# A change to a kernel

A Trainium2 kernel in raw Bass. Each change is traced through the code before it is run; then its result is given, and at the end why.

## The inputs

From the reference program:

~~~python
D_MODEL = 1024
BATCH = 1
SEQ = 512
DEPTH = 2
GRID_W = 64
CTX_LEN = 256
N_MIXERS = 2
N_CONV_LAYERS = (DEPTH + 1) // 2
N_ATTN_LAYERS = DEPTH // 2
CONV_WIDTH = 31
HEAD_DIM = 64
N_HEADS = D_MODEL // HEAD_DIM
N_KV_HEADS = N_HEADS // 4
GQA_GROUP = N_HEADS // N_KV_HEADS
QKV_DIM = (N_HEADS + 2 * N_KV_HEADS) * HEAD_DIM
WINDOW = 128
BLOCK = 128
ROPE_BASE = 10000.0
D_FF = 2816
FFN_CONV_WIDTH = 3
EPS = 1e-6
NEG = -1e30
DEPTH_2 = 1
MIX_WIDTH = D_MODEL
ATTN_HEADS = 6
ATTN_KV_HEADS = 2
ATTN_GROUP = ATTN_HEADS // ATTN_KV_HEADS
ATTN_WIDTH = ATTN_HEADS * HEAD_DIM
ATTN_KV_WIDTH = ATTN_KV_HEADS * HEAD_DIM
BLOCK_Q = 128
N_BUCKETS = 32
MAX_EXACT = N_BUCKETS // 2
MAX_DISTANCE = WINDOW
RWKV_HEADS = 6
RWKV_HEAD_DIM = 64
RWKV_WIDTH = RWKV_HEADS * RWKV_HEAD_DIM
D_DECAY_LORA = 32
D_AAA_LORA = 32
D_MV_LORA = 16
D_GATE_LORA = 64
RWKV_SHIFT_COLS = 3 * RWKV_WIDTH + D_DECAY_LORA + D_AAA_LORA + D_GATE_LORA
MEM_TOKENS = 256
MEM_HEADS = 4
CONV_WIDTH_2 = 3
def setup_inputs(seed=0):
    out = dict(first_inputs(seed))
    for name, value in second_inputs(seed + 1).items():
        if name != "x":
            out[name + "_2"] = value
    return out
def setup_inputs(seed=0):
    import zlib
    import numpy as np
    out = dict(_drawn_inputs(seed))
    spreads = {}
    factors = {'norm1_g': 3.09,
     'conv_b_pw1': 8.0,
     'conv_b_dw': 4.605,
     'conv_ln_g': 2.749,
     'conv_ln_b': 7.936,
     'conv_b_pw2': 4.519,
     'attn_sink': 64.0,
     'ffn_b_dw': 4.151,
     'attn_q_norm_2': 5.678,
     'attn_k_norm_2': 5.225,
     'attn_sinks_2': 41.488,
     'rwkv_w2_2': 8.394,
     'rwkv_k_k_2': 26.946,
     'rwkv_ln_b_2': 33.91,
     'mem_norm_g_2': 6.989,
     'mem_q_norm_2': 8.0,
     'mem_k_norm_2': 8.0,
     'conv_b_2': 11.91,
     'rel_bias_2': 4.381,
     'rwkv_a2_2': 3.026,
     'rwkv_k_a_2': 4.545,
     'rwkv_ln_w_2': 6.387,
     'ffn_norm_g_2': 2.743}
    for name, (base, spread) in spreads.items():
        noise = np.random.default_rng([zlib.crc32(name.encode()), seed]).standard_normal(out[name].shape)
        drawn = base * np.exp(spread * noise) if base else spread * noise
        out[name] = jnp.asarray(drawn.astype(out[name].dtype))
    for name, factor in factors.items():
        out[name] = (out[name] * factor).astype(out[name].dtype)
    return out
~~~

## The kernel

This version passes the check below. Parts that the changes do not touch are left out, as marked.

~~~python
from contextlib import ExitStack
import concourse.bass as bass
from concourse import mybir
import numpy as np
P = 128
D = 1024
KD = D // P
SEQ = 512
CTX = 256
TOK = SEQ + CTX
DFF = 2816
FT = DFF // P
HALF = FT // 2
HD = 64
# ... lines 15 to 20 left out
KAPPA = float(np.exp(-0.5))
NEG = -1e30
F32 = mybir.dt.float32
F32R = mybir.dt.float32r
U32 = mybir.dt.uint32
ALU = mybir.AluOpType
# ... lines 27 to 32 stand in the diff
    ("c", 8), ("c_ctx", 8), ("ada_b", 96), ("norm1_g", 16), ("norm2_g", 16), ("final_g", 8),
    ("conv_b_pw1", 16), ("conv_w_dw", 8 * TAPS), ("conv_b_dw", 8), ("conv_ln_g", 8), ("conv_ln_b", 8),
    ("conv_b_pw2", 8), ("ffn_w_dw", 2 * 3 * 2 * FT), ("ffn_b_dw", 2 * 2 * FT),
    ("mix_norm_g_2", 8), ("mem_norm_g_2", 8), ("ffn_norm_g_2", 8), ("conv_w_2", 3 * 2 * FT),
# ... lines 37 to 68 left out
def constants():
# ... lines 70 to 84 left out
    inv = np.float32(10000.0) ** (-np.arange(n_freq, dtype=np.float32) / np.float32(n_freq))
    pos = np.arange(SEQ)
    row, col = (pos // 64).astype(np.float32), (pos % 64).astype(np.float32)
    ang = np.concatenate([row[None] * inv[:, None], col[None] * inv[:, None]], 0).astype(np.float32)
    cos, sin = np.tile(np.cos(ang), (4, 1)), np.tile(np.sin(ang), (4, 1))
    q, k = np.arange(P)[:, None], np.arange(P)[None]
    before = np.where(k >= q, 0.0, NEG).astype(np.float32)
    after = np.where(k <= q, 0.0, NEG).astype(np.float32)
    first = np.concatenate([rot, low, high, cos, sin, before, after], 1)
    anti = eye[:, ::-1].copy()
# ... lines 95 to 105 stand in the diff
    inside = (dist >= 0) & (dist < 128)
    dd = np.clip(dist, 0, 127)
    large = 16 + (np.log(np.maximum(dd, 1).astype(np.float32) / np.float32(16)) / np.float32(np.log(128 / 16))
                  * np.float32(16)).astype(np.int32)
    bucket = np.where(dd < 16, dd, np.minimum(large, 31))
    hot = np.zeros((P, 384), np.float32)
# ... lines 112 to 115 left out
class Program:
    def __init__(self, nc, ctx, A):
# ... lines 118 to 124 left out
        def at(name, offset, shape, dt=F32):
# ... lines 126 to 153 left out
        self.one = at("one", region(32), [8])
# ... lines 155 to 198 left out
        def nxt(name, shape, dt=F32):
            nonlocal o
            t = at(name, o, shape, dt)
            o += int(np.prod(shape)) * 4
            return t
# ... lines 204 to 229 left out
        self.k2_hi = nxt("k2_hi", [2, SEQ], F32R)
        self.fr2 = nxt("fr2", [2 * P], F32R)
        assert o <= r_g + 2 * 640 * 4
        o = r_g + 2 * 640 * 4
        self.pj_r = at("pj_r", o, [17, SEQ], F32R)
# ... lines 235 to 241 stand in the diff
        self.w0b = nxt("w0b", [384])
        r_av = o
        self.av = nxt("av", [3, SEQ])
        assert o <= r_g + 2 * HALF * TOK * 4, o - r_g
        o = r_av
        self.hot = nxt("hot", [384])
        self.rr = nxt("rr", [384])
        self.relb = nxt("relb", [8])
        self.tz = at("tz", r_s + 13312, [6, 2 * P])
        o = r_s
        self.sig = nxt("sig", [4, 384])
        self.ex = nxt("ex", [3, SEQ])
        self.dd = nxt("dd", [2, SEQ])
        self.hq = nxt("hq", [2, SEQ])
        o = r_s
        self.m4 = nxt("m4", [2, 6, 512])
# ... lines 258 to 265 stand in the diff
        o = r_mkv
        self.x0 = nxt("x0", [384])
# ... lines 268 to 274 stand in the diff
        self.ps = ctx.enter_context(nc.psum_tensor("ps", [P, 4096], F32))
    def sem(self, name, counting=True):
        return self.ctx.enter_context(self.nc.semaphore(name))
    def pair(self, n, lo=0, hi=TOK):
        return self.ps[:, n * 1024 + lo:n * 1024 + hi]
# ... lines 280 to 297 left out
def build_in(nc, ctx, A, out, stop):
    M = Program(nc, ctx, A)
    sem = M.sem
    ident, ones, head1 = M.kb[:, 0:P], M.kb[:, P:2 * P], M.kb[:, 2 * P:3 * P]
# ... lines 302 to 445 left out
    def high(act, name, it, u):
# ... lines 447 to 457 left out
        act.activation(M.w_hi[:, slot, 0:K * P], M.raw[:, slot, 0:K * P], ACT.Copy).then_inc(hi_ready, 1)
# ... lines 459 to 469 left out
    def tile_products(pe, name, u, t0, tn, k):
        K, q0 = ROWS_OF[name], Q0[name]
        slot, pair = (q0 + u) % 2, PW1_PAIR[u] if name == "pw1" else (q0 + u) % 4
        hi, lo = moved(name)
# ... lines 474 to 488 left out
        for n, (t0, tn) in enumerate(segs):
# ... lines 490 to 496 left out
        for step in range(KD + LAG):
# ... lines 498 to 531 left out
    def start_sp(sp):
# ... lines 533 to 551 left out
        sp.dma_start(M.sinks[:, 0:16], A["attn_sink"][0:1, :].to_broadcast([P, 16])).then_inc(s_cst, 16)
        sp.dma_start(M.sinks[:, 16:22], A["attn_sinks_2"][0:1, :].to_broadcast([P, 6])).then_inc(s_cst, 16)
# ... lines 554 to 558 left out
    def ada_first_load(eng, tiles):
        for n in tiles:
            eng.dma_start(M.ada_first[n], ada_src[:, 0, :, n * 256:(n + 1) * 256]).then_inc(s_ada[n], 16)
# ... lines 562 to 617 left out
    def start_act(act):
        for k in range(KD):
            act.wait_ge(start_t, done(k + 1))
            act.activation(M.h[:, k, :], M.pair(k % 3), ACT.Copy).then_inc(start_c, 1)
        for n, bank in enumerate(PRM_BANKS):
# ... lines 623 to 639 left out
        at = mods_at(g) + n % 4 // 2 * P
# ... lines 641 to 660 left out
    def group_act(act, g, layer, column):
# ... lines 662 to 665 left out
        act.activation(rows_, M.ps[:, mods_at(g):mods_at(g) + 256], ACT.Copy).then_inc(mod_rows, 1)
        act.wait_ge(mod_rows, done(g + 1))
        at = layer * 6 * D + column
# ... lines 669 to 750 left out
    def norm_source(eng, name, k):
        if name == "ln":
            eng.wait_ge(cv_cent, done(k + 1))
            return M.cv[:, k, 0:TOK]
        if name == "n10":
            eng.wait_ge(start_c, done(k + 1))
        else:
            eng.wait_ge(h_ready, done(H[NORM_H[name]] - 8 + k + 1))
# ... lines 759 to 767 left out
        for t0, tn in (BOTH if w == TOK else LAT):
# ... lines 769 to 784 left out
    def add_square_dve(dve, name, k):
# ... lines 786 to 791 left out
        dve.tensor_tensor(M.n_t[:, 0, 0:w], M.n_sq[:, k % 2, 0:w], M.n_t[:, 0, 0:w], ALU.add).then_inc(sq_used, 1)
    def early_act(act, stream, m):
        if stream in EARLY and m:
            square_act(act, EARLY[stream], m - 1)
        if stream == "down11":
            if m < KD:
                act.wait_ge(mem_t, done(m + 1))
                act.activation(M.h[:, m, SEQ:TOK], M.pair(m % 4, SEQ, SEQ + CTX), ACT.Copy).then_inc(mem_ready, 1)
# ... lines 800 to 825 left out
    def parts_act(act, X, k):
        t0, t1 = X.cols
# ... lines 828 to 836 left out
        act.activation(X.hi[:, k, :], M.h[:, k, t0:t1], ACT.Identity, scale=X.gain(k), bias=0.0).then_inc(X.high, 1)
        if k >= 2:
            act.wait_ge(X.sum, done(k - 1))
        for n, g in enumerate(X.squares):
            dst = M.n_sq if k else M.n_t
            ins = act.activation(dst[:, n, t0:t1], M.h[:, k, t0:t1], ACT.Square, scale=g(k) if g else 1.0)
        ins.then_inc(X.sq, 1)
    def parts_dve(dve, X, k):
        t0, t1 = X.cols
        dve.wait_ge(X.high, done(k + 1))
        dve.scalar_tensor_tensor(out=X.lo[:, k, :], in0=M.h[:, k, t0:t1], scalar=X.gain(k),
                                 in1=X.hi[:, k, :].bitcast(F32), op0=ALU.mult, op1=ALU.subtract).then_inc(X.x, 1)
# ... lines 849 to 853 left out
        for n in range(len(X.squares)):
            ins = dve.tensor_tensor(M.n_t[:, n, t0:t1], M.n_sq[:, n, t0:t1], M.n_t[:, n, t0:t1], ALU.add)
        ins.then_inc(X.sum, 1)
# ... lines 857 to 883 left out
    def mix_stats_dve(dve):
# ... lines 885 to 887 left out
        dve.tensor_tensor(M.rt0[:, :], odd(3), M.rt0[:, :], ALU.add).then_inc(mix_t, 1)
# ... lines 889 to 901 left out
    def norm_act(act, name):
# ... lines 903 to 915 left out
        for k in range(KD):
# ... lines 917 to 923 left out
            for s, t0, t1 in norm_segs(name):
                scale, shift = scale_of(name, k, s)
                ins = act.activation(dst[:, t0:t1], M.n_t[:, k % 2, t0:t1], fn, scale=scale, bias=shift)
            act.drain()
            act.activation(M.x_hi[:, k, 0:w], M.n_y[:, k % 2, 0:w], ACT.Copy).then_inc(y_ready, 1)
# ... lines 929 to 948 left out
    def prime(eng, sems):
        for s_ in sems:
            eng.drain().then_inc(s_, LEAD)
# ... lines 952 to 984 left out
    M.rows_out_t = rows_out
# ... lines 986 to 990 left out
    DVE_TAPS = TAPS - PE_TAPS
    NEXT_AT = 18
    def pw1_dve(dve):
        q0 = Q0["pw1"]
        cw = COL["conv_w_dw"]
        def gated(j):
            dve.wait_ge(tile_done, done(q0 + 2 * j + 2))
            dve.wait_ge(gate_ready, done(j + 1))
            for t0, t1, at in ((0, SEQ, VLAT), (SEQ, TOK, VCTX)):
                ins = dve.scalar_tensor_tensor(out=M.vp[:, j, at:at + t1 - t0], in0=M.pair(j % 2, t0, t1),
                                               scalar=M.col("conv_b_pw1", j), in1=M.gate[:, j % 2, t0:t1],
                                               op0=ALU.add, op1=ALU.mult)
            ins.then_inc(v_ready, 1)
        dve.wait_ge(zero_ready, done(3))
        gated(0)
        for j in range(8):
            dve.wait_ge(v_ready, done(j + 1))
            dve.wait_ge(pe_taps, done(j + 1))
            for i in range(DVE_TAPS):
# ... lines 1010 to 1012 left out
                for n, (t0, t1, at) in enumerate(((0, SEQ, VLAT), (SEQ, TOK, VCTX))):
# ... lines 1014 to 1016 left out
                    step = 2 * (DVE_TAPS * j + i) + n
                    if i:
                        dve.wait_ge(tap_done, done(step - 1))
# ... lines 1020 to 1051 left out
        for t0, t1, half in ((0, 384, 0), (384, SEQ, 1), (SEQ, TOK, 1)):
# ... lines 1053 to 1055 left out
        for t0, tn in BOTH:
# ... lines 1057 to 1059 left out
    def diag_pool(pool, j):
        if j >= 2:
            pool.wait_ge(pe_taps, done(j - 1))
        for tap in range(PE_TAPS):
            c = COL["conv_w_dw"] + tap * 8 + j
            ins = pool.tensor_scalar(M.diag[j % 2][tap], ident, M.prm[:, c:c + 1], None, ALU.mult)
        ins.then_inc(diag_ready, 1)
    def cv_sum_pool(pool, j):
# ... lines 1068 to 1072 left out
        if j == 1:
            pool.tensor_tensor(M.cv_sum, halves(0), halves(1), ALU.add).then_inc(cv_sum, 1)
            return
        pool.wait_ge(cv_sum, done(j - 1))
        pool.tensor_tensor(M.cv_sum, M.cv_sum, halves(j), ALU.add).then_inc(cv_sum, 1)
# ... lines 1078 to 1086 left out
    def mean_dve(dve):
        pair = Q0["pw2"] % 4
        dve.wait_ge(mu_ready, done(1))
        for k in range(KD):
            dve.scalar_tensor_tensor(out=M.cv[:, k, :], in0=M.pair(pair), scalar=-1.0 / D, in1=M.cv[:, k, :],
                                     op0=ALU.mult, op1=ALU.add).then_inc(cv_cent, 1)
    def pw2_act(act):
        q0 = Q0["pw2"]
        for m in range(8):
            high(act, "pw2", m // 4, m % 4)
            act.wait_ge(tile_done, done(q0 + m + 1))
            for s, (t0, tn) in enumerate(BOTH):
                o = M.pair((q0 + m) % 4, t0, t0 + tn)
                ins = act.activation(o, o, ACT.Identity, scale=M.mods[:, 16 + m, s:s + 1],
                                     bias=M.b2g1[:, s, m:m + 1])
            ins.then_inc(f_res, 1)
            early_act(act, "pw2", m)
        early_act(act, "pw2", 8)
    def pw2_dve(dve):
        q0 = Q0["pw2"]
        for m in range(8):
            dve.wait_ge(f_res, done(m + 1))
            dve.tensor_tensor(M.h[:, m, :], M.pair((q0 + m) % 4), M.h[:, m, :], ALU.add).then_inc(evac, 1)
# ... lines 1110 to 1120 left out
    def up_act(act, b, hf, w):
# ... lines 1122 to 1124 left out
        for it, u in chunks(act, 2 * HALF):
# ... lines 1126 to 1135 left out
            for t, pr, dst in ((0, pa, M.f_a), (1, pb, M.f_b)):
                ins = act.activation(dst[:, slot, 0:w], M.pair(pr, 0, w), ACT.Identity,
                                     scale=ffn_cols(b, zero_tap, t, hf, j), bias=ffn_cols(b, None, t, hf, j))
            ins.then_inc(mid_ready, 1)
# ... lines 1140 to 1143 left out
            act.activation(g_hi[:, bass.ds(j, 1), 0:w], M.pair(pb, 0, w), ACT.Copy).then_inc(ghi_ready, 1)
    def up_dve(dve, b, hf, w):
# ... lines 1146 to 1149 left out
        for it, u in chunks(dve, 2 * HALF):
            if b == 2:
                o = M.pair((q0 + u) % 4, 0, w)
                dve.wait_ge(tile_done, done(q0 + 4 * it + u + 1))
                ins = dve.tensor_tensor(o, o, M.rt[:, :], ALU.mult)
                if u % 2:
                    ins.then_inc(scaled, 1)
# ... lines 1157 to 1162 left out
            for n, tap in enumerate(t for t in range(3) if SHIFTS[b][t]):
# ... lines 1164 to 1166 left out
                for t, pr, dst in ((0, pa, M.f_a), (1, pb, M.f_b)):
                    for t0, t1 in segs:
                        o0, o1 = (t0 - sh, t1) if sh < 0 else (t0, t1 - sh)
                        ins = dve.scalar_tensor_tensor(
# ... lines 1171 to 1173 left out
            ins.then_inc(taps_ready, 1)
# ... lines 1175 to 1239 left out
    def att_pe(pe, X):
# ... lines 1241 to 1248 left out
        def turn(u):
            x = X.units[u]
            pe.wait_ge(att_n, done(X.u0 + u + 1))
            for m, (k0, nk, _) in enumerate(x.parts):
                j = X.piece[u] + m
                if j >= 3:
                    eng, count = X.pieces[j - 3]
# ... lines 1256 to 1285 left out
    def bring_out(eng, copy, X, u, which, turned, brought):
        x, g = X.units[u], X.group_of[u]
        for m, (k0, nk, by) in enumerate(x.parts):
# ... lines 1289 to 1291 left out
            eng.wait_ge(turned, done(X.t0 + j + 1))
            if g >= 2:
                eng.wait_ge(att_o, done(X.g0 + g - 1))
# ... lines 1295 to 1297 left out
    def att_dve(dve, X):
# ... lines 1299 to 1312 left out
        def low(g):
            grp = X.groups[g]
            dve.wait_ge(att_h, done(X.g0 + g + 1))
            dve.tensor_tensor(grp.lo, grp.acc, grp.hi.bitcast(F32), ALU.subtract).then_inc(att_x, 1)
# ... lines 1317 to 1325 left out
    def att_act(act, X):
        n_u = len(X.units)
        def exps(u):
            x, b = X.units[u], u % 4
            act.wait_ge(att_m, done(X.u0 + u + 1))
            if u >= 3:
                act.wait_ge(att_t, done(X.t0 + X.turned[u - 3]))
# ... lines 1333 to 1337 left out
        def high_part(g):
            grp = X.groups[g]
            act.wait_ge(att_o, done(X.g0 + g + 1))
            act.activation(grp.hi, grp.acc, ACT.Copy).then_inc(att_h, 1)
# ... lines 1342 to 1353 left out
    def qkv_act(act):
        q0 = Q0["qkv"]
        def split(n):
            act.wait_ge(q_sum, done(n + 1))
            act.activation(M.q2[0:HD, n, 0, :], rope_ps(n)[0:HD, :], ACT.Copy)
            act.activation(M.q2[HD:P, n, 1, :], rope_ps(n)[HD:P, :], ACT.Copy).then_inc(q_hi, 1)
        for n in range(12):
# ... lines 1361 to 1363 left out
            if n < 8:
                if n >= 4:
                    act.wait_ge(q_sum, done(n - 3))
                act.activation(M.qs[:, n % 4, :], M.pair(pr, 0, SEQ), ACT.Copy).then_inc(evac, 1)
            else:
                dst = (M.k_ if n < 10 else M.v_)[:, n % 2, :]
                act.activation(dst, M.pair(pr), ACT.Copy).then_inc(evac, 1)
# ... lines 1371 to 1403 left out
    def qkv_dve(dve):
# ... lines 1405 to 1410 left out
        for n, x in enumerate(rope_tiles()):
# ... lines 1412 to 1416 left out
            if n < 8:
                dve.tensor_tensor(rope_ps(n), rope_ps(n), M.gate[:, n % 2, 0:SEQ], ALU.add).then_inc(q_sum, 1)
            else:
                dve.tensor_tensor(x, rope_ps(n), M.gate[:, n % 2, 0:SEQ], ALU.add).then_inc(rope_c, 1)
# ... lines 1421 to 1450 left out
    def prep_act(act):
        for g in range(4):
            act.wait_ge(turn_t, done(g + 1 + g // 2))
            act.activation(M.k_hi[:, g, :], M.pair(DUP_PAIR[g]), ACT.Copy).then_inc(turn_c, 1)
# ... lines 1455 to 1463 left out
    def groups1():
        eye_r, ones_r = M.fr[:, 0:P], M.fr[:, P:2 * P]
        before, after = M.fr[:, 2 * P:3 * P], M.fr[:, 3 * P:4 * P]
        out_ = []
        for g in range(4):
            for i in range(4):
                lo, hi = max(i - 1, 0), min(i + 1, 3)
                nb = (hi - lo + 1) * P
                nk = CTX + nb
                heads = []
# ... lines 1474 to 1510 left out
    def wo_dve(dve):
        q0 = Q0["wo"]
        for m in range(8):
            dve.wait_ge(tile_done, done(q0 + m + 1))
            o = M.h[:, m, 0:SEQ]
            dve.scalar_tensor_tensor(out=o, in0=M.pair((q0 + m) % 4, 0, SEQ), scalar=M.mods[:, 48 + 16 + m, 0:1],
                                     in1=o, op0=ALU.mult, op1=ALU.add).then_inc(evac, 1)
# ... lines 1518 to 1520 left out
    class Steps:
        def __init__(self, name, names):
            self.sem, self.names, self.next = sem(name), names, 0
        def after(self, eng, name):
            eng.wait_ge(self.sem, done(self.names.index(name) + 1))
        def mark(self, ins, name):
            assert self.names[self.next] == name, (self.names[self.next], name)
            self.next += 1
            ins.then_inc(self.sem, 1)
# ... lines 1530 to 1583 stand in the diff
        act.wait_ge(g_ready, done(4 * HALF))
        act.dma_start(M.ks[:, :], A["k_second"]).then_inc(s_k2, 16)
        act.dma_start(M.lw[0:32, :], A["rwkv_w2_2"][0]).then_inc(s_k2, 16)
        act.dma_start(M.lw[32:64, :], A["rwkv_a2_2"][0]).then_inc(s_k2, 16)
        act.dma_start(M.lw[64:128, :], A["rwkv_g2_2"][0]).then_inc(s_k2, 16)
        act.dma_start(M.w0b[:, :], A["rwkv_w0_2"][0:1, :].to_broadcast([P, 384])).then_inc(s_k2, 16)
# ... lines 1590 to 1643 left out
        V_S.mark(dve.scalar_tensor_tensor(out=x if i in (3, 6, 7) else odd(r, w), in0=x, scalar=M.col(gain),
                                          in1=odd(r, w), op0=ALU.mult, op1=ALU.mult), f"head{i}")
# ... lines 1646 to 1711 left out
    BIAS_BANK = (0, 1, 3)
    def w_in_act(act):
# ... lines 1714 to 1717 left out
        for p in range(17):
# ... lines 1719 to 1736 left out
            if p == 9:
                T_S.after(act, "mkd")
                for b in (0, 1):
                    ins = act.activation(M.x_hi[:, 2 * b:2 * b + 2, SEQ:TOK], halves(odd(b)), ACT.Copy)
# ... lines 1741 to 1746 left out
            if p == 12:
# ... lines 1748 to 1751 left out
                for g in (0, 1):
                    ins = act.activation(M.k2_hi[:, g, :], odd(g), ACT.Copy)
# ... lines 1754 to 1759 left out
            if p == 15:
                T_S.after(act, "bias")
                for n in range(3):
                    ins = act.activation(M.bias[:, 2 * n:2 * n + 2, :], halves(odd(BIAS_BANK[n])), ACT.Copy,
                                         scale=1.0 / SCALE)
                S_S.mark(ins, "bhi")
    def w_in_dve(dve):
# ... lines 1767 to 1781 left out
        for p in range(17):
# ... lines 1783 to 1801 left out
            if p == 10:
                S_S.after(dve, "mkhi")
                for b in (0, 1):
                    ins = dve.tensor_tensor(M.x_lo[:, 2 * b:2 * b + 2, SEQ:TOK], halves(odd(b)),
# ... lines 1806 to 1810 left out
            if p == 13:
                S_S.after(dve, "khi")
                for g in (0, 1):
                    ins = dve.tensor_tensor(M.k2_lo[g][:, :], odd(g), M.k2_hi[:, g, :].bitcast(F32), ALU.subtract)
                V_S.mark(ins, "klo")
            if p == 16:
                S_S.after(dve, "bhi")
                for n in range(3):
                    ins = dve.scalar_tensor_tensor(out=M.bias_lo[:, 2 * n:2 * n + 2, :], in0=halves(odd(BIAS_BANK[n])),
# ... lines 1820 to 1823 left out
    def groups2():
        out_ = []
        for i in range(4):
            lo = max(i - 1, 0)
            nb = (i - lo + 1) * P
            heads = []
# ... lines 1830 to 1855 left out
        for hh in range(4):
            rows_ = slice(HD * (hh % 2), HD * (hh % 2) + HD)
            heads = []
# ... lines 1859 to 1873 left out
    r_t = [M.pj[:, 5 + c, :] for c in C3]
    k_t = [M.pj[:, 8 + c, :] for c in C3]
# ... lines 1876 to 1878 left out
    kk_t = [M.pj[:, 3, :], M.pj[:, 4, :], M.pj[:, 15, :]]
    a_t = [M.av[:, c, :] for c in C3]
# ... lines 1881 to 1925 left out
    def rw_pre_act(act):
# ... lines 1927 to 1950 left out
        def exps(c):
# ... lines 1952 to 1954 left out
            for n in N4:
# ... lines 1956 to 1959 left out
                ins = act.activation(M.ex[:, 2, t], sums(c)[:, n, 0, :], ACT.Exp, scale=KAPPA, bias=minus)
# ... lines 1961 to 2009 left out
    def by_parity(hh):
        at = (6 + hh % 2) * 512 + (hh // 2) * HD
        return M.ps[:, at:at + HD]
    def bank(b, n=384, at=0):
        return M.ps[:, b * 512 + at:b * 512 + at + n]
    def heads(ap, h=3):
        return ap.rearrange("p (h x) -> p h x", h=h)
    def of_parity(ap, p):
        return ap.rearrange("p (c a x) -> p a c x", c=3, a=2)[:, p, :, :]
    STATE_AT = 256
# ... lines 2020 to 2065 stand in the diff
            if q_ == 0:
                if n:
                    V_S.after(pe, f"yn{n - 1}")
            else:
                S_S.after(pe, f"tok{q_ - 2}{n}" if q_ == 2 else f"yt{n - 1}") if q_ == 2 or n else None
# ... lines 2071 to 2097 stand in the diff
            for c in C3:
                for hh in (2 * c, 2 * c + 1):
                    pe.matmul(place(hh), M.tok[:, 0, hh * HD:(hh + 1) * HD], M.u[:, hh * HD:(hh + 1) * HD],
                              start=True, stop=False, skip_group_check=True)
                for hh in (2 * c, 2 * c + 1):
                    mm = pe.matmul(place(hh), M.tok[:, 1, hh * HD:(hh + 1) * HD], M.tok[:, 2, hh * HD:(hh + 1) * HD],
# ... lines 2104 to 2110 stand in the diff
                    pe.matmul(by_parity(hh), M.m4[:, n % 2, hh, 3 * P:4 * P], M.tok[:, 2, hh * HD:(hh + 1) * HD],
                              start=True, stop=False)
                for hh in (2 * c, 2 * c + 1):
                    mm = pe.matmul(by_parity(hh), M.m4[:, n % 2, hh, P:2 * P], M.u[:, hh * HD:(hh + 1) * HD],
# ... lines 2115 to 2119 left out
        def turned(n):
            V_S.after(pe, f"yn{n}")
            for c in C3:
                mm = pe.transpose(bank(6, P, c * P), M.y[:, c * P:(c + 1) * P], ident)
            T_S.mark(mm, f"yt{n}")
        V_S.after(pe, "ezs")
        for n in N4:
# ... lines 2127 to 2166 stand in the diff
        def turned(n):
            T_S.after(act, f"yt{n}")
            for c in C3:
                ins = act.activation(M.y1[:, c, :], bank(6, P, c * P), ACT.Identity,
                                     scale=M.col("rwkv_ln_w_2", c), bias=M.col("rwkv_ln_b_2", c))
            S_S.mark(ins, f"yt{n}")
        def high_part(n):
            V_S.after(act, f"y3{n}")
            S_S.mark(act.activation(M.x_hi[:, 3:6, n * P:(n + 1) * P], M.y1[:, :, :], ACT.Copy), f"hi{n}")
        def tokens(n, q_):
            T_S.after(act, f"tok{q_}{n}")
# ... lines 2178 to 2202 stand in the diff
            V_S.mark(dve.copy_predicated(M.m4[:, n % 2, hs, :],
                                         k_mask4.bitcast(U32).unsqueeze(1).to_broadcast([P, 3, 512]),
                                         heads(M.ps[:, 1536 * gr:1536 * (gr + 1)])), f"mask{gr}{n}")
            V_S.after(dve, f"mask{gr}{n}")
            V_S.mark(level(dve, n, 0, gr), f"lv0{gr}{n}")
        def inv_start(n, gr):
            hs = slice(3 * gr, 3 * gr + 3)
# ... lines 2210 to 2224 stand in the diff
            return M.gn[:, i, :].unsqueeze(2).to_broadcast([P, 6, HD])
        def state_and_variance(n):
            T_S.after(dve, f"y{n}")
            if n < 3:
                ps_s = M.ps[:, 7 * 512 + STATE_AT:7 * 512 + STATE_AT + 192].rearrange("p (c x) -> p c x", c=3)
                if n:
                    dve.tensor_tensor(M.z[:, :, :], ps_s, M.z[:, :, :], ALU.add)
                    dve.drain()
                for c in C3:
                    src = M.z[:, c, :] if n else ps_s[:, c, :]
                    ins = dve.tensor_scalar(M.z[:, c, :], src, M.cend[:, 3, c, n:n + 1], None, ALU.mult)
# ... lines 2236 to 2249 left out
        def normed(n):
# ... lines 2251 to 2254 left out
        def gated(n):
            S_S.after(dve, f"yt{n}")
            for c in C3:
                b = M.h[:, 2 * c + n // 2, SEQ + (n % 2) * P:SEQ + (n % 2 + 1) * P]
                dve.tensor_tensor(M.y1[:, c, :], M.y1[:, c, :], b, ALU.add)
            dve.drain()
            V_S.mark(dve.tensor_tensor(M.y1[:, :, :], M.y1[:, :, :], M.pj[:, 0:3, n * P:(n + 1) * P], ALU.mult), f"y3{n}")
        def low_part(n):
# ... lines 2263 to 2280 stand in the diff
        q0 = Q0["w_out"]
        def final(m):
            o = M.h[:, m, 0:SEQ]
            dve.scalar_tensor_tensor(out=o, in0=o, scalar=M.col("final_g", m), in1=M.r1[:, :], op0=ALU.mult, op1=ALU.mult)
        final(0)
        for m in range(8):
# ... lines 2287 to 2291 left out
            dve.tensor_tensor(o, M.pair((q0 + m) % 4, 0, SEQ), o, ALU.add).then_inc(evac, 1)
# ... lines 2293 to 2295 left out
    M.n_param_dma = count_param_dmas()
# ... lines 2297 to 2309 left out
    def _(pool):
        prime(pool, [P_S.sem, lo_ready, zero_ready, diag_ready, cv_sum])
# ... lines 2312 to 2319 left out
        pool.wait_ge(start_c, done(3 + KD))
        pool.memset(M.vp[:, :, :], 0.0).then_inc(zero_ready, 1)
        for name in used_streams:
            if name == "w_out":
                low_stream(pool, name, 0, 2)
                V_S.after(pool, "abc2")
                pool.memset(M.m4[:, :, :, :], 0.0).then_inc(zero_ready, 1)
                rw_pool(pool)
                low_stream(pool, name, 2, 8)
                continue
            if name == "pw1":
                pw1_pool(pool)
# ... lines 2332 to 2342 left out
        for st in order:
# ... lines 2344 to 2380 left out
        for st in order:
# ... lines 2382 to 2428 left out
        for st in order:
# ... lines 2430 to 2483 left out
~~~

## The check

Each version is built for the chip and then run in the instruction-level simulator with its race detector on. The run must end, and the outputs must be finite and agree with the reference within bounds. A version can fail by a data race, a semaphore race, a deadlock, NaN or inf, wrong values, a read of memory that it has not written, or a refusal by the build. The simulator fills memory that was never written with NaN and refuses most reads of bytes that still belong to an earlier tile.

## Change 1, to the kernel above

~~~diff
--- before.py
+++ after.py
@@ -27,6 +27,7 @@
 ACT = mybir.ActivationFunctionType
 AX = mybir.AxisListType
 LEAD = 8
+LEVELS = 6
 def done(n):
     return n + LEAD
 PARAM_ROWS = [
@@ -95,11 +96,13 @@
     s, t = q, k
     strict, upto = (s < t).astype(np.float32), (s <= t).astype(np.float32)
     tri = np.concatenate([upto, strict], 1)
-    mask = np.concatenate([strict, upto, strict, upto], 1)
-    levels = []
-    for e in range(7):
+    sb, tb = s % HD, np.arange(HD)[None]
+    blocks = np.concatenate([(sb < tb).astype(np.float32), np.repeat((s < HD).astype(np.float32), HD, 1)], 1)
+    mask = np.concatenate([blocks, upto, strict, upto], 1)
+    levels = [(sb == tb).astype(np.float32)]
+    for e in range(LEVELS):
         b = 1 << e
-        levels.append(((s // (2 * b) == t // (2 * b)) & (s // b % 2 == 0) & (t // b % 2 == 1)).astype(np.float32))
+        levels.append(((sb // (2 * b) == tb // (2 * b)) & (sb // b % 2 == 0) & (tb // b % 2 == 1)).astype(np.float32))
     second = np.concatenate([low, high, anti, tri, mask] + levels, 1)
     j = np.arange(384)
     dist = 255 - j
@@ -235,7 +238,7 @@
         self.pj = nxt("pj", [17, SEQ])
         r_mkv = o
         self.mkv = nxt("mkv", [4, CTX])
-        self.ks = nxt("ks", [3 * P + 2 * P + 4 * P + 7 * P])
+        self.ks = nxt("ks", [3 * P + 2 * P + 4 * P + 7 * P])[:, 0:9 * P + (LEVELS + 1) * HD]
         r_b = o
         self.bias = nxt("bias", [6, 2 * P], F32R)
         self.lw = nxt("lw", [384])
@@ -258,8 +261,8 @@
         assert o <= r_s + 8 * ln
         behind = [at(f"behind{i}", r_x + i * KD * TOK * 4, [KD, TOK]) for i in (0, 1)]
         self.kg = behind[1][:, 6:8, SEQ:TOK]
-        self.lv, self.mt = (behind[0][:, 0:6, SEQ + i * P:SEQ + (i + 1) * P] for i in (0, 1))
-        self.inv_t = [behind[1][:, 0:6, SEQ + i * P:SEQ + (i + 1) * P] for i in (0, 1)]
+        self.lv, self.mt = (behind[0][:, 0:6, SEQ + i * HD:SEQ + (i + 1) * HD] for i in (0, 1))
+        self.inv_t = [behind[1][:, 0:6, SEQ + i * HD:SEQ + (i + 1) * HD] for i in (0, 1)]
         o = r_b
         self.tok = nxt("tok", [3, 384])
         self.y = nxt("y", [384])
@@ -268,7 +271,7 @@
         self.u = nxt("u", [384])
         self.z = nxt("z", [3, HD])
         o = r_g
-        self.inv = nxt("inv", [6, P])
+        self.inv = nxt("inv", [6, HD])
         self.y1 = nxt("y1", [3, P])
         self.ysq = at("ysq", self.mod_rows_at, [384])
         self.at = at
@@ -1530,54 +1533,55 @@
     N4, C3 = range(4), range(3)
     def tensor_steps(n):
         last = {e: [f"{s}{n - 1}" for s in x] if n else [] for e, x in
-                {-1: ["x0"], 0: ["u"], 1: ["s", "y"], 3: ["yt"]}.items()}
-        own = {3: [f"tok0{n}"], 5: [f"tok1{n}", f"tok2{n}"]}
+                {-1: ["x0a"], 0: ["ua"], 1: ["x0b"], 2: ["ub"], 3: ["s", "y"], 5: ["yt"]}.items()}
         out_ = [f"mat0{n}", f"mat1{n}"] + last[-1] + [f"m00{n}", f"m01{n}"] + last[0]
-        for e in range(1, 7):
-            out_ += [f"mt{e}0{n}", f"mt{e}1{n}"] + last.get(e, []) + own.get(e, [])
+        for e in range(1, LEVELS):
+            out_ += [f"mt{e}0{n}", f"mt{e}1{n}"] + last.get(e, []) + ([f"tok0{n}"] if e == 5 else [])
             out_ += [f"inv{e}0{n}", f"inv{e}1{n}"]
-        return out_
+        return out_ + [f"tok1{n}", f"tok2{n}"]
     def scalar_steps(n):
-        last = {e: [f"{x}{n - 1}"] if n else [] for e, x in {-1: "x0", 0: "u", 2: "sd", 3: "yt", 4: "hi"}.items()}
-        own = {3: [f"tok0{n}"], 5: [f"tok1{n}", f"tok2{n}"]}
+        last = {e: [f"{x}{n - 1}"] if n else [] for e, x in
+                {-1: "x0a", 0: "ua", 1: "x0b", 2: "ub", 4: "sd", 5: "yt", 6: "hi"}.items()}
         out_ = last[-1] + last[0]
-        for e in range(1, 7):
-            out_ += [f"mt{e}0{n}", f"mt{e}1{n}"] + last.get(e, []) + own.get(e, [])
-        return out_
+        for e in range(1, LEVELS):
+            out_ += [f"mt{e}0{n}", f"mt{e}1{n}"] + last.get(e, [])
+        return out_ + [f"tok0{n}", f"tok1{n}", f"tok2{n}"] + last[6]
     def vector_steps(n):
         last = {e: [f"{s}{n - 1}" for s in x] if n else [] for e, x in
-                {1: ["st", "var"], 2: ["yn"], 3: ["y3"], 4: ["lo"]}.items()}
+                {3: ["st", "var"], 4: ["yn"], 5: ["y3"]}.items()}
         out_ = [f"mask0{n}", f"lv00{n}", f"mask1{n}", f"lv01{n}"]
-        for e in range(7):
+        for e in range(LEVELS):
             out_ += [f"inv{e}0{n}", f"inv{e}1{n}"] + last.get(e, [])
+            out_ += [f"lo{n - 2}"] if e == 0 and n >= 2 else []
         return out_
     T_S = Steps("step_t", [f"head{i}" for i in (6, 7, 0, 1, 2, 3, 4, 5)] + ["mkd", "rr", "kd", "vt", "mv", "bias"]
                 + [f"z{n}" for n in N4] + [f"a{c}" for c in C3] + ["kk0", "bonus0"] + [f"g{c}" for c in C3]
                 + ["cum0", "cum1", "cum2", "kk1", "bonus1", "kk2", "bonus2"]
-                + [x for n in N4 for x in tensor_steps(n)] + ["x03", "u3", "y3", "yt3"])
+                + [x for n in N4 for x in tensor_steps(n)] + ["x0a3", "ua3", "x0b3", "ub3", "y3", "yt3"])
     S_S = Steps("step_s", ["fr", "sq6", "rms6", "sq7", "rms7", "sq0", "rms0", "sq1", "rms1", "sq2", "qhi0", "rms2", "sq3",
                            "qhi1", "rms3", "sq4", "qhi2", "os7", "rms4", "sq5", "os8", "rms5", "qhi4", "os9", "qhi5",
                            "mkhi", "os10", "os11", "rr", "os12", "khi", "vt", "os13", "mv", "os14", "os15", "bhi",
                            "os16", "low"]
                 + [f"sig{n}" for n in N4] + [f"a{c}" for c in C3] + ["kk0"] + [f"g{c}" for c in C3]
                 + ["cend0", "exp0", "cend1", "kk1", "exp1", "cend2", "kk2", "exp2", "ez"]
-                + [x for n in N4 for x in scalar_steps(n)] + ["x03", "u3", "sd3", "yt3", "hi3"])
+                + [x for n in N4 for x in scalar_steps(n)] + ["x0a3", "ua3", "x0b3", "ub3", "sd3", "yt3", "hi3"])
     V_S = Steps("step_v", ["fr", "head6", "head7", "head0", "head1", "qlo0", "head2", "qlo1", "head3", "qlo2", "y7", "head4",
                            "y8", "head5", "qlo4", "y9", "qlo5", "y10", "mklo", "y11", "y12", "y13", "klo", "y14",
                            "y15", "y16", "blo"] + [f"z{n}" for n in N4]
                 + ["kk0", "rk0", "kn0", "bonus0", "cend0", "abc0"]
                 + [x for c in (1, 2) for x in (f"cend{c}", f"kk{c}", f"rk{c}", f"kn{c}", f"bonus{c}", f"abc{c}")]
                 + ["ezs"]
-                + [x for n in N4 for x in vector_steps(n)] + ["var3", "yn3", "y33", "lo3"])
-    P_S = Steps("step_p", [f"lv{e}{gr}{n}" for n in N4 for e in range(1, 7) for gr in (0, 1)])
+                + [x for n in N4 for x in vector_steps(n)] + ["lo2", "var3", "yn3", "y33", "lo3"])
+    P_S = Steps("step_p", [f"lv{e}{gr}{n}" for n in N4 for e in range(1, LEVELS) for gr in (0, 1)])
     s_k2 = sem("s_k2", False)
     s_rr = sem("s_rr", False)
     s_tz = sem("s_tz", False)
     k_low, k_high, k_anti = (M.ks[:, i * P:(i + 1) * P] for i in range(3))
     k_tri = M.ks[:, 3 * P:5 * P]
     k_mask4 = M.ks[:, 5 * P:9 * P]
+    k_eye = M.ks[:, 9 * P:9 * P + HD]
     def k_level(e):
-        return M.ks[:, (9 + e) * P:(10 + e) * P]
+        return M.ks[:, 9 * P + (1 + e) * HD:9 * P + (2 + e) * HD]
     rr_dram = nc.dram_tensor("rr_scratch", (6, 384), F32, kind="Internal").ap()
     def tables_act(act):
         act.wait_ge(tile_done, done(Q0["mem_kv"]))
@@ -2020,46 +2024,56 @@
     GROUPS = ((0, range(0, 3)), (1, range(3, 6)))
     def level(eng, n, e, gr):
         hs = slice(3 * gr, 3 * gr + 3)
-        return eng.tensor_tensor(M.lv[:, hs, :], M.m4[:, n % 2, hs, 0:P],
-                                 k_level(e).unsqueeze(1).to_broadcast([P, 3, P]), ALU.mult)
+        return eng.tensor_tensor(M.lv[:, hs, :], M.m4[:, n % 2, hs, 0:HD],
+                                 k_level(e).unsqueeze(1).to_broadcast([P, 3, HD]), ALU.mult)
     def rw_pool(pool):
         for n in N4:
-            for e in range(1, 7):
+            for e in range(1, LEVELS):
                 for gr in (0, 1):
                     if e == 1:
                         V_S.after(pool, f"inv0{gr}{n}")
                     else:
                         T_S.after(pool, f"mt{e - 1}{gr}{n}")
                     P_S.mark(level(pool, n, e, gr), f"lv{e}{gr}{n}")
+    HALVES = (slice(0, HD), slice(HD, P))
     def rw_pe(pe):
         def mats(n, gr, hs):
             if n:
-                V_S.after(pe, f"inv6{gr}{n - 1}")
+                V_S.after(pe, f"inv5{gr}{n - 1}")
             t = slice(n * P, (n + 1) * P)
+            t0, t1 = slice(n * P, n * P + HD), slice(n * P + HD, (n + 1) * P)
             for hh in hs:
                 r, c = head_rows(hh), hh // 2
-                for q_, (lhs, rhs) in enumerate(((a_t, kk_t), (a_t, r_t), (k_t, kk_t), (k_t, r_t))):
+                pe.matmul(bank(hh, P)[HALVES[0], :], a_t[c][r, t0], kk_t[c][r, t], start=True, stop=True)
+                pe.matmul(bank(hh, HD)[HALVES[1], :], a_t[c][r, t1], kk_t[c][r, t1], start=True, stop=True)
+                for q_, (lhs, rhs) in ((1, (a_t, r_t)), (2, (k_t, kk_t)), (3, (k_t, r_t))):
                     mm = pe.matmul(bank(hh, P, q_ * P), lhs[c][r, t], rhs[c][r, t], start=True, stop=True)
             T_S.mark(mm, f"mat{gr}{n}")
         def first_level(n, gr, hs):
             V_S.after(pe, f"lv0{gr}{n}")
             for i, hh in enumerate(hs):
-                mm = pe.transpose(bank(3 * gr, P, i * P), M.lv[:, hh, :], ident)
+                for b in HALVES:
+                    mm = pe.matmul(bank(3 * gr, HD, i * HD)[b, :], M.lv[b, hh, :], ident[b, b], start=True, stop=True)
             T_S.mark(mm, f"m0{gr}{n}")
         def level_times_inv(n, e, gr, hs):
             P_S.after(pe, f"lv{e}{gr}{n}")
             V_S.after(pe, f"inv{e - 1}{gr}{n}")
             for i, hh in enumerate(hs):
-                mm = pe.matmul(bank(3 * gr, P, i * P), M.lv[:, hh, :], M.inv[:, hh, :], start=True, stop=True)
+                for b in HALVES:
+                    mm = pe.matmul(bank(3 * gr, HD, i * HD)[b, :], M.lv[b, hh, :], M.inv[b, hh, :], start=True, stop=True)
             T_S.mark(mm, f"mt{e}{gr}{n}")
         def inv_step(n, e, gr, hs):
             S_S.after(pe, f"mt{e}{gr}{n}")
             inv_t = M.inv_t[n % 2]
-            if e < 6:
+            if e < LEVELS - 1:
                 for i, hh in enumerate(hs):
-                    pe.matmul(bank(3 * gr + 1, P, i * P), inv_t[:, hh, :], M.mt[:, hh, :], start=True, stop=True)
+                    for b in HALVES:
+                        pe.matmul(bank(3 * gr + 1, HD, i * HD)[b, :], inv_t[b, hh, :], M.mt[b, hh, :], start=True,
+                                  stop=True)
             for i, hh in enumerate(hs):
-                mm = pe.matmul(bank(3 * gr + 2, P, i * P), M.mt[:, hh, :], inv_t[:, hh, :], start=True, stop=True)
+                for b in HALVES:
+                    mm = pe.matmul(bank(3 * gr + 2, HD, i * HD)[b, :], M.mt[b, hh, :], inv_t[b, hh, :], start=True,
+                                   stop=True)
             T_S.mark(mm, f"inv{e}{gr}{n}")
         def tokens(n, q_):
             t = slice(n * P, (n + 1) * P)
@@ -2071,27 +2085,37 @@
             for c in C3:
                 mm = pe.transpose(bank((7, 6, 7)[q_], P, c * P), (a_t, k_t, v_t)[q_][c][:, t], ident)
             T_S.mark(mm, f"tok{q_}{n}")
-        def x0(n):
-            S_S.after(pe, f"tok2{n}")
-            if n:
-                V_S.after(pe, f"st{n - 1}")
-            t = slice(n * P, (n + 1) * P)
+        def x0(n, half):
+            b = HALVES[half]
+            if half == 0:
+                S_S.after(pe, f"tok2{n}")
+                if n:
+                    V_S.after(pe, f"st{n - 1}")
+            else:
+                S_S.after(pe, f"ua{n}")
+            t = slice(n * P + half * HD, n * P + half * HD + HD)
+            upto = slice(0, HD + half * HD)
             for c in C3:
-                for hh in (2 * c, 2 * c + 1):
-                    mm = pe.matmul(by_parity(hh), M.m4[:, n % 2, hh, 2 * P:3 * P], M.tok[:, 2, hh * HD:(hh + 1) * HD],
-                                   start=True, stop=(n == 0))
-                for hh in (2 * c, 2 * c + 1) if n else ():
+                pair_ = (2 * c, 2 * c + 1)
+                for hh in pair_:
+                    mm = pe.matmul(by_parity(hh)[b, :], M.m4[upto, n % 2, hh, 2 * P + half * HD:2 * P + half * HD + HD],
+                                   M.tok[upto, 2, hh * HD:(hh + 1) * HD], start=True, stop=(n == 0 and half == 0))
+                for hh in pair_ if n else ():
                     r = head_rows(hh)
-                    mm = pe.matmul(by_parity(hh), kk_t[c][r, t], M.z[r, c, :], start=False, stop=True)
-            T_S.mark(mm, f"x0{n}")
-        def u(n):
-            S_S.after(pe, f"x0{n}")
+                    mm = pe.matmul(by_parity(hh)[b, :], kk_t[c][r, t], M.z[r, c, :], start=False, stop=(half == 0))
+                for hh in pair_ if half else ():
+                    mm = pe.matmul(by_parity(hh)[b, :], M.m4[HALVES[0], n % 2, hh, HD:P],
+                                   M.u[HALVES[0], hh * HD:(hh + 1) * HD], start=False, stop=True)
+            T_S.mark(mm, f"x0{'ab'[half]}{n}")
+        def u(n, half):
+            b = HALVES[half]
+            S_S.after(pe, f"x0{'ab'[half]}{n}")
             for hh in H6:
-                mm = pe.matmul(bank(6, HD, hh * HD), M.inv_t[n % 2][:, hh, :], M.x0[:, hh * HD:(hh + 1) * HD],
+                mm = pe.matmul(bank(6, HD, hh * HD)[b, :], M.inv_t[n % 2][b, hh, :], M.x0[b, hh * HD:(hh + 1) * HD],
                                start=True, stop=True)
-            T_S.mark(mm, f"u{n}")
+            T_S.mark(mm, f"u{'ab'[half]}{n}")
         def state(n):
-            S_S.after(pe, f"u{n}")
+            S_S.after(pe, f"ub{n}")
             def place(hh):
                 at = 7 * 512 + STATE_AT + hh // 2 * HD
                 return M.ps[head_rows(hh), at:at + HD]
@@ -2104,7 +2128,7 @@
                                    start=False, stop=True, skip_group_check=True)
             T_S.mark(mm, f"s{n}")
         def y(n):
-            S_S.after(pe, f"u{n}")
+            S_S.after(pe, f"ub{n}")
             t = slice(n * P, (n + 1) * P)
             for c in C3:
                 for hh in (2 * c, 2 * c + 1):
@@ -2127,40 +2151,46 @@
             for gr, hs in GROUPS:
                 mats(n, gr, hs)
             if n:
-                x0(n - 1)
+                x0(n - 1, 0)
             for gr, hs in GROUPS:
                 first_level(n, gr, hs)
             if n:
-                u(n - 1)
-            for e in range(1, 7):
+                u(n - 1, 0)
+            for e in range(1, LEVELS):
                 for gr, hs in GROUPS:
                     level_times_inv(n, e, gr, hs)
                 if n and e == 1:
+                    x0(n - 1, 1)
+                if n and e == 2:
+                    u(n - 1, 1)
+                if n and e == 3:
                     state(n - 1)
                     y(n - 1)
-                if e == 3:
+                if e == 5:
                     if n:
                         turned(n - 1)
                     tokens(n, 0)
-                if e == 5:
-                    tokens(n, 1)
-                    tokens(n, 2)
                 for gr, hs in GROUPS:
                     inv_step(n, e, gr, hs)
-        V_S.after(pe, "inv613")
-        x0(3)
-        u(3)
+            tokens(n, 1)
+            tokens(n, 2)
+        V_S.after(pe, "inv513")
+        for half in (0, 1):
+            x0(3, half)
+            u(3, half)
         y(3)
         turned(3)
     def rw_act(act):
-        def x0(n):
-            T_S.after(act, f"x0{n}")
+        def x0(n, half):
+            b = HALVES[half]
+            T_S.after(act, f"x0{'ab'[half]}{n}")
             for p in (0, 1):
-                ins = act.activation(of_parity(M.x0[:, :], p), heads(bank(6 + p, 192)), ACT.Copy)
-            S_S.mark(ins, f"x0{n}")
-        def u(n):
-            T_S.after(act, f"u{n}")
-            S_S.mark(act.activation(M.u[:, :], bank(6), ACT.Copy), f"u{n}")
+                ins = act.activation(of_parity(M.x0[b, :], p), heads(bank(6 + p, 192)[b, :]), ACT.Copy)
+            S_S.mark(ins, f"x0{'ab'[half]}{n}")
+        def u(n, half):
+            b = HALVES[half]
+            T_S.after(act, f"u{'ab'[half]}{n}")
+            S_S.mark(act.activation(M.u[b, :], bank(6)[b, :], ACT.Copy), f"u{'ab'[half]}{n}")
         def deviation(n):
             V_S.after(act, f"var{n}")
             S_S.mark(act.activation(M.gn[:, 2, :], M.gn[:, 1, :], ACT.Sqrt, scale=1.0 / HD, bias=gn_eps_col), f"sd{n}")
@@ -2178,25 +2208,32 @@
             S_S.mark(act.activation(M.tok[:, q_, :], bank((7, 6, 7)[q_]), ACT.Copy), f"tok{q_}{n}")
         for n in N4:
             if n:
-                x0(n - 1)
-                u(n - 1)
-            for e in range(1, 7):
+                x0(n - 1, 0)
+                u(n - 1, 0)
+            for e in range(1, LEVELS):
                 for gr in (0, 1):
                     T_S.after(act, f"mt{e}{gr}{n}")
-                    S_S.mark(act.activation(M.mt[:, 3 * gr:3 * gr + 3, :], heads(bank(3 * gr)), ACT.Copy),
+                    S_S.mark(act.activation(M.mt[:, 3 * gr:3 * gr + 3, :], heads(bank(3 * gr, 3 * HD)), ACT.Copy),
                              f"mt{e}{gr}{n}")
+                if n and e == 1:
+                    x0(n - 1, 1)
                 if n and e == 2:
+                    u(n - 1, 1)
+                if n and e == 4:
                     deviation(n - 1)
-                if n and e == 3:
+                if n and e == 5:
                     turned(n - 1)
-                if n and e == 4:
-                    high_part(n - 1)
-                for q_ in {3: (0,), 5: (1, 2)}.get(e, ()):
-                    tokens(n, q_)
-        for step in (x0, u, deviation, turned, high_part):
+            for q_ in (0, 1, 2):
+                tokens(n, q_)
+            if n:
+                high_part(n - 1)
+        for half in (0, 1):
+            x0(3, half)
+            u(3, half)
+        for step in (deviation, turned, high_part):
             step(3)
     def rw_dve(dve):
-        eye3 = ident.unsqueeze(1).to_broadcast([P, 3, P])
+        eye3 = k_eye.unsqueeze(1).to_broadcast([P, 3, HD])
         def masked(n, gr):
             hs = slice(3 * gr, 3 * gr + 3)
             T_S.after(dve, f"mat{gr}{n}")
@@ -2210,15 +2247,15 @@
             V_S.after(dve, f"lv0{gr}{n}")
             dve.tensor_tensor(M.inv_t[n % 2][:, hs, :], M.lv[:, hs, :], eye3, ALU.add)
             T_S.after(dve, f"m0{gr}{n}")
-            dve.tensor_tensor(M.inv[:, hs, :], heads(bank(3 * gr)), eye3, ALU.add)
+            dve.tensor_tensor(M.inv[:, hs, :], heads(bank(3 * gr, 3 * HD)), eye3, ALU.add)
             V_S.mark(dve.drain(), f"inv0{gr}{n}")
         def inv_sums(n, e, gr):
             hs = slice(3 * gr, 3 * gr + 3)
             inv, inv_t = M.inv[:, hs, :], M.inv_t[n % 2][:, hs, :]
             T_S.after(dve, f"inv{e}{gr}{n}")
-            if e < 6:
-                dve.tensor_tensor(inv, heads(bank(3 * gr + 1)), inv, ALU.add)
-            dve.tensor_tensor(inv_t, heads(bank(3 * gr + 2)), inv_t, ALU.add)
+            if e < LEVELS - 1:
+                dve.tensor_tensor(inv, heads(bank(3 * gr + 1, 3 * HD)), inv, ALU.add)
+            dve.tensor_tensor(inv_t, heads(bank(3 * gr + 2, 3 * HD)), inv_t, ALU.add)
             V_S.mark(dve.drain(), f"inv{e}{gr}{n}")
         y6, q6 = heads(M.y[:, :], 6), heads(M.ysq[:, :], 6)
         def over_head(i):
@@ -2263,18 +2300,21 @@
             S_S.after(dve, f"hi{n}")
             V_S.mark(dve.tensor_tensor(M.x_lo[:, 3:6, n * P:(n + 1) * P], M.y1[:, :, :],
                                        M.x_hi[:, 3:6, n * P:(n + 1) * P].bitcast(F32), ALU.subtract), f"lo{n}")
-        of_last = {1: state_and_variance, 2: normed, 3: gated, 4: low_part}
+        of_last = {3: state_and_variance, 4: normed, 5: gated}
         dve.wait_ge(zero_ready, done(4))
         for n in N4:
             for gr in (0, 1):
                 masked(n, gr)
             for gr in (0, 1):
                 inv_start(n, gr)
-            for e in range(1, 7):
+            if n >= 2:
+                low_part(n - 2)
+            for e in range(1, LEVELS):
                 for gr in (0, 1):
                     inv_sums(n, e, gr)
                 if n and e in of_last:
                     of_last[e](n - 1)
+        low_part(2)
         for step in (state_and_variance, normed, gated, low_part):
             step(3)
     def w_out_dve(dve):
~~~

### Trace

1. The diff, hunk by hunk.
 - `LEVELS = 6` is added.
 - `constants()`: the first 128 mask columns become `blocks`; level masks become 64 wide, one eye plus six levels.
 - `ks` is sliced to 9·128+448 = 1600 columns.
 - `lv`, `mt`, `inv_t` shrink to 64-column slots from SEQ; `inv` becomes `[6, HD]`, which moves `y1`.
 - Step lists: `x0`/`u` split into a and b; e stops at 5; `tok1`, `tok2`, `hi` and `lo` move.
 - `k_eye`, `k_level`, `level` and `rw_pool` go to 64 columns and levels 1 to 5.
 - `rw_pe`: `mats`, levels and inverse steps per half (banks 0-5); `x0`, `u` per half (banks 6, 7).
 - `rw_act`, `rw_dve`: evacuations per half, `heads(bank(.., 3*HD))`, `low_part(n-2)` moved.

2. Constants. `s` is [128,1] and `tb` is [1,64], so `sb < tb` is [128,64] and the repeat of `s < HD` is [128,64]; `blocks` is [128,128]. `second` holds 128·3 + 256 + 512 + 7·64 = 1600 columns, equal to the `ks` slice that `act.dma_start(M.ks[:, :], A["k_second"])` fills. The declaration of that input is left out. `k_level(0)` starts at 9P+64, behind the eye, and `k_level(5)` ends at 1600. These agree.

3. Buffers. `lv` and `mt` take columns SEQ to SEQ+128, inside their old span; `inv_t` likewise. `inv` now takes r_g to r_g+1536 and `y1` r_g+1536 to r_g+3072, which the old `inv` already occupied in the same phase. No new bytes are claimed.

4. Algebra. For a head, rows 0:64 of the bank get `a_t[t0]` against all 128 `kk_t` columns, and rows 64:128 columns 0:64 get the second diagonal block. The mask keeps strict parts in columns 0:64 and the full off-diagonal block in rows 0:64, columns 64:128. The update adds, so the inverse is (I−M)⁻¹; hence u_b = inv_b(x0_b + M_ba u_a). The third product in `x0(n,1)`, `M.m4[HALVES[0], .., HD:P]` with `M.u[HALVES[0]]`, is that term with the right sign. `ident[b, b]` is an eye in both halves, so `first_level` still transposes. Six levels cover 64.

5. Is the quarter at rows 64:128, columns 64:128 read without having been written? `copy_predicated` reads the whole `M.ps[:, 1536*gr:...]`. For n=0 the earlier full-height pair products (`M.pair(...)` spans 768 columns) covered columns 64:128 of banks 0-5, so the bytes are old and finite. For n≥1 some were rewritten by `mt` at `bank(3*gr)`; `mats` waits `inv5{gr}{n-1}`, so those are ordered. The mask there is zero, and `M.m4` there holds the memset zero. Nothing reads that quarter later: `level` takes `0:HD` and `x0` takes rows 0:64.

6. Step lists against issue order. PE at n=1: mat01, mat11, x0a0, m0 pair, ua0; e=1 mt, x0b0, inv; e=2 mt, ub0, inv; e=3 mt, s0, y0, inv; e=4; e=5 mt, yt0, tok01, inv; then tok11, tok21. `tensor_steps` gives the same. ACT: x0a, ua, mt1, x0b, mt2, ub, mt3, mt4, sd, mt5, yt, tok0-2, hi; equal to `scalar_steps`. DVE: `lo0` stands at n=2 and `lo1` at n=3 after the inv0 pair; the tail is lo2, var3, yn3, y33, lo3. Equal. All asserts hold.

7. Deadlock, middle trip n=2. PE `x0(1,0)` waits tok21 and st0, both from trip 1. PE `u(1,0)` waits ACT's x0a. `x0(1,1)` waits ua, which ACT issues before mt1. At e=2 `ub` needs x0b, issued by ACT after mt1. At e=3 `state` needs ub, issued after mt2. DVE's st/var need only T y1; ACT's sd follows mt4, which needs inv3, marked before var. PE `turned(1)` at e=5 needs yn1, which DVE reaches after inv4 and sd. `tok1` needs yt, `tok2` needs tok0; `hi` needs y3, which needs yt, issued before. `low_part(0)` needs hi0 of trip 1. No cycle appears; the tail follows in the same order.

8. Reuse of SBUF. `inv_t[n%2]` is rewritten by `inv_start(n)` after mat n, and PE's `u(n-2,1)` came earlier in trip n−1. `M.tok` is overwritten after T tok0, behind `state` and `y` of n−1. Does the delayed `low_part` let ACT overwrite `y1`? `turned(n-1)` waits yt, which waits yn{n-1}, marked after lo{n-2} on DVE. In the tail yt3 waits yn3, after lo2. That closes. Pool's `lv` writes wait `inv0` or `mt{e-1}`, which follow the last PE read.

9. PSUM reuse across engines. `u(n,0)` writes bank 6 after S x0a; `x0(n,1)` writes rows 64:128 of banks 6 and 7 after S ua; `u(n,1)` after S x0b; `y` after S ub. `tok0` in bank 7 waits yn, after the state read and variance; `tok1` waits yt, `tok2` waits tok0. `x0(n,0)` waits tok2. After `mt{e}`, bank 3gr is rewritten only after V inv{e}, which lies behind S mt{e}. No engine pair meets in a bank.

10. Accumulation flags. The Trainium skill's PSUM page says a first matmul clears bits over the bank and the written quadrants. In `x0` each pair's groups sit in different banks (6 and 7) and finish before the next `c` starts, so no open group loses its bits. Stop flags: half 0 stops at the first product for n=0 and at `z` otherwise; half 1 stops at the `u` term.

11. Row tiles on PE. Diagonal products alternate row tiles 0 and 64 in one bank, but with outputs in quadrants 0-1 and 2-3. The PSUM page reports different quadrants clean for pairs of two engines, and for row tiles it reports the error in one bank and quadrant. Harder: in `x0(n,1)`, odd `hh` gets `z` from rows 64:128 and then the `u` term from rows 0:64, both in bank 7, quadrants 2-3. Half 0 has the mirror case, `m4` rows 0:64 then `z` rows 64:128. Can they overlap? Between the two stands the even head's product on rows 0:64 in bank 6, and the TensorE page says matmuls start and end in program order. The row-0 tile is busy with that middle product in half 1; in half 0 the `z` of the odd head follows a middle product that itself queued behind `m4` on row 0. So the earlier product has streamed by then. The margin is thin on hardware, yet the printed order keeps them apart.

12. Legality. Output starts are partitions 0 or 64, contraction partitions match between operands, matmul widths are at most 128, and ACT evacuates 64 partitions from 0 or 64. `heads(bank(6+p,192)[b,:])` is [64,3,64], matching `of_parity`.

13. Forecast. No certain fault was found. The riskiest new access is the odd head's pair of products from disjoint row tiles into bank 7; the `for hh in pair_` interleaving separates them. The unwritten quarter read is closed by the zero in `blocks` and the older writes. A pass is likelier, with a bank conflict as the remaining risk.

Verdict before the run: it passes the check (chance of passing: 73 in 100).

### Result

The version failed with a data race.

~~~text
PsumBankConflict: PSUM bank conflict (core 0): PE WRITE(ps) and the earlier PE WRITE(ps) both use PSUM bank 7, partitions 0-31, and nothing orders them: the earlier instruction is PE instruction #9679 and engine PE is only synchronized with PE instructions through #9647. PSUM collision: two Tensor Engine matmuls from different row tiles (stationary operands at SBUF partitions 0 and 64, tiling mode 64x64) write the same PSUM bank quadrant (partitions 0-63 and 0-63) without ordering. The PE array runs different row tiles of one tiling mode concurrently; on trn2 this is NRT error 1004 (PSUM_COLLISION) at 4 or more fp32 columns per matmul and silently wrong sums at 1-2 columns.
Prior Instruction I-13529 :  PE Matmult out=[dt.float32@ps_set+3584:[[4096, 64], [1, 64]]] in=[dt.float32@tok_140_set+832:[[1152, 64], [1, 64]], dt.float32@m4_137_set+3840:[[6144, 64], [1, 64]]] start_tensor_calc=True stop_tensor_calc=False tile_size=(64, 64) tile_position=(0, 0) 
Current Instruction I-13531 :  PE Matmult out=[dt.float32@ps_set+3584:[[4096, 64], [1, 64]]] in=[dt.float32@z_144_set+12288:[[192, 64], [1, 64]], dt.float32@pj_122_set+558720:[[8704, 64], [1, 64]]] start_tensor_calc=False stop_tensor_calc=True tile_size=(64, 64) tile_position=(64, 0) 
~~~

## Trying a fix

The message names `x0(1, 0)`, head 1. I-13529 multiplies `m4` by `tok` on row tile 0 and writes bank 7, partitions 0-63; I-13531 adds `kk_t` times `z` there from row tile 64. Both are 64x64 and no wait separates them. The new `upto` cut the first product's contraction to 64 rows. In half 1 the odd heads' `z` and `u` products repeat the slip in partitions 64-127. Both need a full-height contraction, as the old `m4` product had. `m4` is zero in the added rows, by the strict mask and by `blocks`. `tok` is complete, but rows 64-127 of `u` are not yet written at n=0, so the first `u` copy must fill them; bank 6 holds the `tok1` transposes there. A reorder leaves both row tiles in one bank.

~~~diff
--- before.py
+++ after.py
@@ -2095,16 +2095,15 @@
                 S_S.after(pe, f"ua{n}")
             t = slice(n * P + half * HD, n * P + half * HD + HD)
-            upto = slice(0, HD + half * HD)
             for c in C3:
                 pair_ = (2 * c, 2 * c + 1)
                 for hh in pair_:
-                    mm = pe.matmul(by_parity(hh)[b, :], M.m4[upto, n % 2, hh, 2 * P + half * HD:2 * P + half * HD + HD],
-                                   M.tok[upto, 2, hh * HD:(hh + 1) * HD], start=True, stop=(n == 0 and half == 0))
+                    mm = pe.matmul(by_parity(hh)[b, :], M.m4[:, n % 2, hh, 2 * P + half * HD:2 * P + half * HD + HD],
+                                   M.tok[:, 2, hh * HD:(hh + 1) * HD], start=True, stop=(n == 0 and half == 0))
                 for hh in pair_ if n else ():
                     r = head_rows(hh)
                     mm = pe.matmul(by_parity(hh)[b, :], kk_t[c][r, t], M.z[r, c, :], start=False, stop=(half == 0))
                 for hh in pair_ if half else ():
-                    mm = pe.matmul(by_parity(hh)[b, :], M.m4[HALVES[0], n % 2, hh, HD:P],
-                                   M.u[HALVES[0], hh * HD:(hh + 1) * HD], start=False, stop=True)
+                    mm = pe.matmul(by_parity(hh)[b, :], M.m4[:, n % 2, hh, HD:P],
+                                   M.u[:, hh * HD:(hh + 1) * HD], start=False, stop=True)
             T_S.mark(mm, f"x0{'ab'[half]}{n}")
         def u(n, half):
@@ -2189,5 +2188,5 @@
             S_S.mark(ins, f"x0{'ab'[half]}{n}")
         def u(n, half):
-            b = HALVES[half]
+            b = HALVES[1] if half else slice(0, P)
             T_S.after(act, f"u{'ab'[half]}{n}")
             S_S.mark(act.activation(M.u[b, :], bank(6)[b, :], ACT.Copy), f"u{'ab'[half]}{n}")
~~~

In `x0` only the `z` products stay 64 rows high, and parity gives each bank one row tile for them. The rest contract 128 rows, a different tiling mode, as in the passing kernel. The new read of bank 6, partitions 64-127, falls after `tok1` and before `x0(n, 1)`, which waits for `ua`; its values are finite and meet zeros of `m4`. The remaining risk is a check that treats modes 128x64 and 64x64 as unordered, or a later fault. Chance of passing: 82 in 100.

The patched version passed the check.

The pass shows that the `x0` conflict is gone and that no second fault stops the run; the patched version was not run on a chip. The patch cures the fault. It gives up the 64-row contractions of the `m4` products in `x0`. The half-1 hunks were not tested alone. "Both need a full-height contraction" is too strong: a real wait between the two row tiles would also order them.

## Why change 1 failed

The rule is in the message and on the Trainium skill's PSUM page: different row tiles of one tiling mode may not write one bank and quadrant unordered, and software must separate them. Before the change the 128-row `m4` product was no row tile of the mode of `z`, and parity kept `z` on one row tile per bank. The page gives error 1004 for such pairs; whether these overlap on the chip, with one row-0 matmul between, is not run.

The trace in hindsight. Step 11 found the exact pair and closed it wrongly: "the earlier product has streamed by then". It took program order and one intervening matmul for an ordering. The TensorE page has matmuls in distinct row groups start about 4 ns apart, and the PSUM page asks software for synchronisation, and a matmul in between is not that. In half 1 the earlier `z` product sits on row tile 64, so the middle product on row tile 0 does not even queue behind it. Step 13 repeats the error where it says that the `for hh in pair_` interleaving separates the two products.

The half-1 pair is a second place with the same slip, which the failing run did not reach.

Step 10's "finish before the next `c` starts" is also issue order only: head 1's `z` on row 64 is followed by head 3's `m4` on row 0, both in bank 7.

The removed line with `M.m4[:, n % 2, hh, 2 * P:3 * P]` showed the protection: a full-height product.

To carry over. When a change narrows a matmul's contraction from 128 rows to 64, list every other matmul that writes the same PSUM bank and quadrant and compare the start partitions of their operands. Two 64-row products of one tiling mode that start at 0 and 64 and write one bank and quadrant need a wait or an explicit drain between them, or else separate banks or quadrants, one start partition for both, or a full-height contraction as in this patch; another matmul between them is not enough.
